# A change to a kernel

A Trainium2 kernel in raw Bass. Each change is traced through the code before it is run; then its result is given, and at the end why.

## The inputs

From the reference program:

~~~python
D_MODEL = 1024
BATCH = 1
SEQ = 256
DEPTH = 1
GRID_W = 64
CTX_LEN = 256
DN_HEADS = 8
DN_HEAD_DIM = 128
DN_WIDTH = DN_HEADS * DN_HEAD_DIM
SHORT_CONV = 5
CHUNK = 64
POOL_GROUPS = 4
POOL_WINDOWS = (2, 4, 8, 16)
POOL_WIDTH = D_MODEL
POOL_GROUP_DIM = POOL_WIDTH // POOL_GROUPS
D_MIX = DN_WIDTH + POOL_WIDTH
PROJ_SIZES = (3 * DN_WIDTH, 4 * DN_HEADS, DN_WIDTH, POOL_WIDTH, POOL_WIDTH)
D_PROJ = sum(PROJ_SIZES)
PROJ_SPLITS = tuple(int(s) for s in np.cumsum(PROJ_SIZES)[:-1])
EPS = 1e-6
DEPTH_2 = 2
N_MIXERS = 2
N_A = (DEPTH_2 + 1) // 2
N_B = DEPTH_2 // 2
N_MOD = 9
D_FF = 2816
CONV_DIM = D_MODEL
CONV_W = 3
MLA_HEADS = 8
QK_NOPE = 128
QK_ROPE = 64
QK_HEAD = QK_NOPE + QK_ROPE
V_HEAD = 128
Q_LORA = 256
KV_LORA = 128
ROPE_BASE = 10000.0
QK_SCALE = QK_HEAD ** -0.5
Q_BLOCK = 128
_drawn_inputs = setup_inputs
def setup_inputs(seed=0):
    out = dict(first_inputs(seed))
    for name, value in second_inputs(seed + 1).items():
        if name != "x":
            out[name + "_2"] = value
    return out
def setup_inputs(seed=0):
    import zlib
    import numpy as np
    out = dict(_drawn_inputs(seed))
    spreads = {}
    factors = {'b_mod': 4.547,
     'ctx_2': 4.112,
     'mla_g_qa_2': 8.0,
     'mla_g_kva_2': 6.451,
     'mla_g_q_2': 8.0,
     'mla_g_k_2': 8.0}
    for name, (base, spread) in spreads.items():
        noise = np.random.default_rng([zlib.crc32(name.encode()), seed]).standard_normal(out[name].shape)
        drawn = base * np.exp(spread * noise) if base else spread * noise
        out[name] = __import__('jax').numpy.asarray(drawn.astype(out[name].dtype))
    for name, factor in factors.items():
        out[name] = (out[name] * factor).astype(out[name].dtype)
    return out
~~~

## The kernel

This version passes the check below. Parts that the changes do not touch are left out, as marked.

~~~python
from contextlib import ExitStack
import numpy as np
import concourse.bass as bass
from concourse import mybir
F32 = mybir.dt.float32
F32R = mybir.dt.float32r
ACT = mybir.ActivationFunctionType
ALU = mybir.AluOpType
AX_X = mybir.AxisListType.X
P = 128
D = 1024
KT = D // P
# ... lines 13 to 16 left out
FT = FF // P
HALF = FT // 2
# ... lines 19 to 23 left out
NOPE, ROPE = 128, 64
QK_HEAD = NOPE + ROPE
TILES_PER_CHUNK = 8
CHUNK = TILES_PER_CHUNK * P
RING = 3
# ... lines 29 to 32 left out
CH_OUT = CH_IN + N_IN
N_OUT = 16
N_FFN = 2 * (2 * HALF + HALF * KT // TILES_PER_CHUNK)
CH_FFN = [CH_OUT + N_OUT, 0, 0, 0]
CH_SC = CH_FFN[0] + N_FFN
N_SC = 32
CH_FFN[1] = CH_SC + N_SC
CH_FFN[2] = CH_FFN[1] + N_FFN
CH_MLA = CH_FFN[2] + N_FFN
N_MLA = 17
CH_FFN[3] = CH_MLA + N_MLA
N_CHUNKS = CH_FFN[3] + N_FFN
AHEAD = 2
N_STREAM = N_CHUNKS + AHEAD + 1
# ... lines 47 to 57 left out
def late_plan():
    ups = [("up", h, f) for h in range(2) for f in range(HALF)]
    downs = [("down", h, d) for h in range(2) for d in range(KT)]
    first = [slot for slot in ups[0:8] for _ in range(2)]
    second = [ups[10]] * 2 + downs[0:8] + [slot for slot in ups[HALF:HALF + 3] for _ in range(2)]
    third = [slot for slot in ups[HALF + 5:2 * HALF] for _ in range(2)] + [downs[8]] * 2 + [downs[9]] * 2
    short = [ups[10]] * 2 + downs[0:6]
    slots, g = {}, LATE_GROUP0
    for n, plan in ((0, (first, second, third)), (1, (first, second, third)), (2, (first, short))):
# ... lines 67 to 130 left out
FFN_FIRST, SC_FIRST, IN_FIRST, OUT_FIRST, MLA_FIRST = 4, 6, 4, 6, 4
def mark_plan():
    stages = {}
    before = [0] * (N_CHUNKS + 1)
    groups_before = {}
    count = groups = 0
    def stage(name, first_chunk, sizes):
# ... lines 138 to 140 left out
        tile = first_chunk * TILES_PER_CHUNK
        for n in sizes:
            if n == MOVING_CHUNK:
                before[tile // TILES_PER_CHUNK] = count
                tile += TILES_PER_CHUNK
# ... lines 146 to 151 left out
            for j in range(turn.k):
                for _ in range(turn.groups):
                    if tile % TILES_PER_CHUNK == 0:
                        before[tile // TILES_PER_CHUNK] = count
                    tile += 1
                    if tile % TILES_PER_CHUNK == 0 or j == turn.k - 1:
# ... lines 158 to 165 left out
    for n in range(4):
        if n == 1:
            stage("sc", CH_SC, [Together(SC_FIRST, 8)] + [8] * (32 - SC_FIRST))
        if n == 3:
            stage("mla", CH_MLA, [Together(MLA_FIRST, 8)] + [2] * 12 + [1] * 8 + [MOVING_CHUNK] + [8] * 8)
        for half in range(2):
            stage(("ffn", n, half), CH_FFN[n] + half * N_FFN // 2,
                  [Together(FFN_FIRST, 8)] + [8] * (2 * HALF - FFN_FIRST) + [HALF] * KT)
    before[N_CHUNKS] = count
    return before, stages, groups_before
CHUNK_BEFORE, GROUP_DONE, GROUPS_BEFORE = mark_plan()
def two_block_kernel(nc, stream, modstream, tokens, ctx2, conds, cols_in, consts_in, rope_tab, count_in, out):
# ... lines 178 to 191 left out
    w_raw = sb("w_raw", [P, RING, CHUNK])
    w_hi = sb("w_hi", [P, RING, CHUNK], F32R)
    w_lo = sb("w_lo", [P, RING, CHUNK], F32R)
# ... lines 195 to 258 left out
    with Scope() as s:
# ... lines 260 to 262 left out
        with Scope() as s2:
            g_hi = s2("g_hi", [P, HALF, T], F32R)
            g_lo = s2("g_lo", [P, HALF, T], F32R)
# ... lines 266 to 290 left out
    raw_full = [sem(f"raw_full{i}") for i in range(RING)]
# ... lines 292 to 301 left out
    w_hi_ready = sem("w_hi_ready")
    w_lo_ready = sem("w_lo_ready")
# ... lines 304 to 346 left out
    def load_chunk(sp, i, slot):
        sp.dma_start(w_raw[:, slot, :], stream[i]).then_inc(raw_full[slot], 16)
    def mod_where(p):
        g, q = p // MOD_PARTS, p % MOD_PARTS
        return (g, q // 2, q % 2) if g < MOD_GROUPS - 1 else (g, q, 0)
    def mod_buffer(p):
        if p < MOD_EARLY:
            return mod_raw[:, p % 3, :], mod_full[p % 3], 16 * (p // 3 + 1)
        n, slot = divmod(p - MOD_EARLY, RECUR_RING)
        return mod_raw[:, slot, :], recur_full[slot], 16 * (n + 1)
    def load_mod(sp, p):
        g, k, half = mod_where(p)
        room, full, _ = mod_buffer(p)
        sp.dma_start(room, modstream[g * MOD_PARTS + 2 * k + half]).then_inc(full, 16)
    def load_late(sp, q):
        g, half, k = LATE_ORDER[q]
        if q >= LATE_RING:
            sp.wait_ge(late_used, q - LATE_RING + 1)
        sp.dma_start(late[:, q % LATE_RING, :], modstream[g * MOD_PARTS + 2 * k + half]).then_inc(late_full[q % LATE_RING], 16)
    def stream_loads(sp, first, last):
        while first < last and first % RING:
            sp.wait_ge(w_lo_ready, first - RING + 1)
            load_chunk(sp, first, first % RING)
            first += 1
        rounds = (last - first) // RING
        if rounds > 0:
            with sp.Fori(0, rounds) as r:
                for s_ in range(RING):
                    sp.wait_ge(w_lo_ready, r * RING + (first + s_ - RING + 1))
                    load_chunk(sp, r * RING + (first + s_), s_)
            first += rounds * RING
        while first < last:
            sp.wait_ge(w_lo_ready, first - RING + 1)
            load_chunk(sp, first, first % RING)
            first += 1
    IN_LOADS = N_IN + AHEAD + 1
    def sp_program(sp):
        sp.dma_start(cond[:], conds[:]).then_inc(cond_in, 16)
        for m in range(3):
            load_mod(sp, m)
        sp.dma_start(h[:], tokens[:]).then_inc(tokens_in, 16)
        sp.dma_start(cols[:], cols_in[:]).then_inc(const_in, 16)
        sp.dma_start(consts[:, 0:2, :], consts_in[:, 0:2, :]).then_inc(const_in, 16)
        for m in range(3, MOD_EARLY):
            sp.wait_ge(mod_used, m - 2)
            load_mod(sp, m)
        for i in range(RING):
            load_chunk(sp, i, i)
        sp.dma_start(consts[:, 2:, :], consts_in[:, 2:, :]).then_inc(masks_in, 16)
        sp.dma_start(inv_cnt[:], count_in[:]).then_inc(masks_in, 16)
        stream_loads(sp, RING, IN_LOADS)
        sp.wait_ge(normed, KT)
        sp.dma_start(h[:, :, L:T], ctx2[:]).then_inc(ctx2_in, 16)
        sp.wait_ge(mod_used, MOD_EARLY)
        for r in range(MOD_LATE - MOD_EARLY):
            if r >= RECUR_RING:
                sp.wait_ge(mod_used, MOD_EARLY + r - RECUR_RING + 1)
            load_mod(sp, MOD_EARLY + r)
            if r == 2:
                for i in range(IN_LOADS, IN_LOADS + RING):
                    sp.wait_ge(w_lo_ready, i - RING + 1)
                    load_chunk(sp, i, i % RING)
        sp.wait_ge(d_o, 8)
        at, q = IN_LOADS + RING, 0
        for n in range(3):
            for half in range(2):
                first = CH_FFN[n] + half * HALF_CHUNKS
                for place in [("up", f, 2 * f + 3) for f in range(HALF)] \
                        + [("down", d, 2 * HALF + HALF * d // TILES_PER_CHUNK + 3) for d in range(KT)]:
                    parts = LATE_SLOTS.get((n, place[0], half, place[1]), ())
                    if parts:
                        stream_loads(sp, at, first + place[2] + 1)
                        at = first + place[2] + 1
                    for _ in parts:
                        load_late(sp, q)
                        q += 1
        assert q == len(LATE_ORDER)
        stream_loads(sp, at, N_STREAM)
    def low_half(pool, i, slot):
        pool.wait_ge(w_hi_ready, i + 1)
# ... lines 427 to 444 stand in the diff
        nc.tensor.matmul(out_ap, wl, hi, start=start, stop=False)
        nc.tensor.matmul(out_ap, wh, hi, start=False, stop=False)
        if before_low is not None:
            before_low()
        return nc.tensor.matmul(out_ap, wh, lo, start=False, stop=stop)
    def linear(pe, key, sizes, first_chunk, rhs, width, group0=0, chunk_off=0, group_off=0,
               before=None, after=None):
        tile = first_chunk * TILES_PER_CHUNK
        first = group0
        for n in sizes:
            turn = n if isinstance(n, Together) else Together(1, n)
            for k in range(turn.k):
                for e in range(first, first + turn.groups):
                    g = GROUPS_BEFORE[key] + e
                    if k == 0 and g >= BANKS:
                        pe.wait_ge(groups_read, g - BANKS + 1 + group_off)
                    if tile % TILES_PER_CHUNK == 0:
                        pe.wait_ge(w_lo_ready, tile // TILES_PER_CHUNK + 1 + chunk_off)
                    before_low = before(e, k) if before is not None else None
                    hi, lo = rhs(e, k)
                    w = width(e) if callable(width) else width
                    last = product3(pe, bank[g % BANKS][:, 0:w], tile, hi, lo, k == 0, k == turn.k - 1,
                                    before_low)
                    tile += 1
                    if tile % TILES_PER_CHUNK == 0 or k == turn.k - 1:
                        last.then_inc(linear_done, 1)
            first += turn.groups
            if after is not None:
                for e in range(first - turn.groups, first):
                    after(e)
    def mod_part(pe, p):
        g, k, half = mod_where(p)
        room, full, count = mod_buffer(p)
        pe.wait_ge(full, count)
        if p % MOD_PARTS == 0 and g:
            pe.wait_ge(mod_copied, g)
        for jj in range(2):
            j = 2 * half + jj
            which = 0 if g * MOD_COLS + j * 512 < 3 * D else 1
            last = nc.tensor.matmul(bank[MOD_BANK][32 * j:32 * j + 32, :], cond[:, which, k, :],
                                    room[:, jj * 512:(jj + 1) * 512],
                                    start=(k == 0), stop=(k == KT - 1))
        last.then_inc(mod_used, 1)
    def mod_turn(pe, g, b=MISC_BANK):
        pe.wait_ge(mod_copied, g + 1)
        if g:
            pe.wait_ge(mod_ready, g)
        for t in range(4):
            last = nc.tensor.transpose(bank[b][:, t * P:(t + 1) * P], mod_row[:, t * P:(t + 1) * P],
                                       C(Const.IDENT))
        last.then_inc(mod_turned, 1)
    def late_sum(pe, g):
        pe.wait_ge(late_used, LATE_LAST[g])
        pe.wait_ge(mod_copied, g)
        for j in range(4 if g < MOD_GROUPS - 1 else 2):
            for c in range(2):
                last = nc.tensor.matmul(bank[MOD_BANK][32 * j:32 * j + 32, :], col(Cols.SEL + 7 - c, 32),
                                        late_acc[:, c, j, :], start=(c == 0), stop=(c == 1))
        last.then_inc(late_summed, 1)
    late_next = [0]
    def dve_late(dve, *slot):
        for g, half, k in LATE_SLOTS.get(slot, ()):
            q = late_next[0]
            late_next[0] += 1
            dve.wait_ge(late_full[q % LATE_RING], 16 * (q // LATE_RING + 1))
            if q:
                dve.wait_ge(late_used, q)
            if half == k == 0 and g > LATE_GROUP0:
                dve.wait_ge(late_summed, g - LATE_GROUP0)
            part = late[:, q % LATE_RING, :]
            for c in range(2):
                acc = late_acc[:, c, 2 * half:2 * half + 2, :].rearrange("p a b -> p (a b)")
                if k == 0:
                    last = nc.vector.tensor_scalar(acc, part, cond[:, 1, k, c:c + 1], None, ALU.mult)
                else:
                    last = nc.vector.scalar_tensor_tensor(acc, part, cond[:, 1, k, c:c + 1], acc, ALU.mult, ALU.add)
            last.then_inc(late_used, 1)
    def act_mod_copy(act, g):
        if g < LATE_GROUP0:
            act.wait_ge(mod_used, MOD_PARTS * (g + 1))
# ... lines 525 to 583 left out
    def dve_norm(dve, i, m, width):
# ... lines 585 to 587 left out
        def low(k):
            dve.wait_ge(norm_hi, KT * i + k + 1)
            shift = NORMS[i][1]
            for c, s_ in sides(width):
                last = nc.vector.scalar_tensor_tensor(n_lo[:, k, s_], nt[:, k % 2, s_],
                                                      mods[:, shift + k, c:c + 1],
                                                      n_hi[:, k, s_].bitcast(F32), ALU.add, ALU.subtract)
            last.then_inc(normed, 1)
        for k in range(KT):
            if k >= 2:
                dve.wait_ge(normed, KT * i + k - 1)
            for c, s_ in sides(width):
                last = nc.vector.scalar_tensor_tensor(nt[:, k % 2, s_], h[:, k, s_],
                                                      gains[:, i, k, c:c + 1], bank[MISC_BANK][:, s_],
# ... lines 602 to 613 left out
    def act_norm(act, i, m, width):
# ... lines 615 to 617 left out
        for k in range(KT):
            act.wait_ge(scaled, KT * i + k + 1)
            for c, s_ in sides(width):
                last = nc.scalar.activation(n_hi[:, k, s_], nt[:, k % 2, s_], ACT.Identity,
                                            bias=mods[:, shift + k, c:c + 1])
            last.then_inc(norm_hi, 1)
    def dve_square(dve, k, s_):
        if k == 0:
            step(nc.vector.tensor_tensor(sq_acc[:, s_], h[:, 0, s_], h[:, 0, s_], ALU.mult))
            return
        square = nc.vector.tensor_tensor(nt[:, k % 2, s_], h[:, k, s_], h[:, k, s_], ALU.mult)
# ... lines 629 to 632 left out
        ins = nc.vector.tensor_tensor(sq_acc[:, s_], sq_acc[:, s_], nt[:, k % 2, s_], ALU.add)
# ... lines 634 to 639 left out
    def split_ahead(act, i, chunk_off=0, mark_off=0, turn_off=0):
        c = i + AHEAD
        act.wait_ge(raw_full[c % RING], 16 * (c // RING + 1) + turn_off)
        if i >= 1:
            act.wait_ge(linear_done, CHUNK_BEFORE[i] + mark_off)
        nc.scalar.copy(w_hi[:, c % RING, :], w_raw[:, c % RING, :]).then_inc(w_hi_ready, 1)
# ... lines 646 to 720 left out
        before = pe_operands(pe, 0)
# ... lines 722 to 861 left out
    def dve_in(dve):
# ... lines 863 to 886 left out
        def u_low(ui):
            dve.wait_ge(u_hi_ready, ui + 1)
            nc.vector.tensor_tensor(u_lo[:, ui % 4, :], boxr[:, ui % 2].rearrange("p r c -> p (r c)"),
                                    u_hi[:, ui % 4, :].bitcast(F32), ALU.subtract).then_inc(u_lo_ready, 1)
# ... lines 891 to 904 left out
        for ui in range(8):
# ... lines 906 to 939 left out
            for r in range(ROWS):
                ins = nc.vector.scalar_tensor_tensor(r_[:, r], r_[:, r], 1.0 / counts[r], u[:, r, 8:8 + GRID_W],
                                                     ALU.mult, ALU.subtract)
# ... lines 943 to 959 left out
        for z in range(8):
# ... lines 961 to 974 left out
            if z == 6:
# ... lines 976 to 984 left out
                nc.vector.tensor_tensor(e_tail[:], tot[:], cum[:], ALU.subtract).then_inc(cum_ready, 1)
# ... lines 986 to 1004 left out
    MOD_SLOTS = {"first": 2, "last": 2}
# ... lines 1006 to 1039 left out
    def pe_recur(pe):
# ... lines 1041 to 1047 left out
        def four(fn, s_):
            for j in range(4):
                last = fn(j)
            last.then_inc(s_, 1)
# ... lines 1052 to 1128 left out
        def inverse(r):
# ... lines 1130 to 1137 left out
            some_mods(r, "first")
# ... lines 1139 to 1241 left out
    def act_recur(act):
# ... lines 1243 to 1269 left out
        for r, (step_, hg) in enumerate(ROUNDS):
# ... lines 1271 to 1273 left out
            mods_copied(r, "first")
# ... lines 1275 to 1372 left out
    def dve_recur(dve):
# ... lines 1374 to 1426 left out
        def state_sum(r, side):
# ... lines 1428 to 1435 left out
            for j in range(4):
                last = nc.vector.scalar_tensor_tensor(
                    st[:, j], st[:, j], e_tot[:, t, gc.start + j:gc.start + j + 1], b4(b0 + 2)[:, j],
                    ALU.mult, ALU.subtract)
# ... lines 1440 to 1449 left out
        for r, (step_, hg) in enumerate(ROUNDS):
# ... lines 1451 to 1458 left out
            turned_groups(r, "first")
# ... lines 1460 to 1478 left out
            for n, d, t, hs, b0, gc in batches:
                w = W[d]
                dve.wait_ge(p_rhs, n + 1)
                if step_:
                    dve.wait_ge(g_ks, n - 3)
                    for j in range(4):
                        last = nc.vector.scalar_tensor_tensor(
                            w["rhs"][:, j], b4(b0 + 2)[:, j], be_cum[:, t, gc.start + j:gc.start + j + 1],
                            w["rhs"][:, j], ALU.mult, ALU.subtract)
# ... lines 1488 to 1503 left out
            turned_groups(r, "last")
# ... lines 1505 to 1589 left out
    def dve_out(dve):
# ... lines 1591 to 1593 left out
        for i in range(4):
            dve.wait_ge(y_hi_ready, i + 1)
            nc.vector.tensor_tensor(y_pair(y_lo, i), y_pair(y_pool, i), y_pair(y_hi, i).bitcast(F32),
                                    ALU.subtract).then_inc(y_lo_ready, 1)
# ... lines 1598 to 1600 left out
        def out_low(i):
            dve.wait_ge(y_hi_ready, 5 + i)
            nc.vector.tensor_tensor(y_pair(y_lo, 4 + i), o_pairs[i], y_pair(y_hi, 4 + i).bitcast(F32),
                                    ALU.subtract).then_inc(y_lo_ready, 1)
# ... lines 1605 to 1634 left out
    HALF_CHUNKS, HALF_GROUPS = N_FFN // 2, 2 * HALF + KT
# ... lines 1636 to 1644 left out
    def halves(eng, n, body):
        if n == 3:
            with eng.Fori(0, 2) as half:
# ... lines 1648 to 1651 left out
    def pe_ffn(pe, n):
        i, m, _, hid0 = FFNS[n]
        w, key, first = ffn_width(n), ("ffn", n, 0), CH_FFN[n]
        pe_norm(pe, m, w, summed=n > 0)
        operands = pe_operands(pe, i)
        def body(half):
# ... lines 1658 to 1664 left out
            def before_up(g, k):
                late(g, k)
                return operands(g, k)
            def before_down(g, k):
                late(g, k)
                if g == 2 * HALF:
                    pe.wait_ge(hid_lo, half * HALF + (hid0 + k + 1))
            linear(pe, key, [Together(FFN_FIRST, KT)] + [KT] * (2 * HALF - FFN_FIRST), first,
                   lambda g, k: (n_hi[:, k, 0:w], n_lo[:, k, 0:w]), w,
                   chunk_off=half * HALF_CHUNKS, group_off=half * HALF_GROUPS, before=before_up)
            linear(pe, key, [HALF] * KT, first + 2 * HALF, lambda g, k: (g_hi[:, k, 0:w], g_lo[:, k, 0:w]), w,
                   group0=2 * HALF, chunk_off=half * HALF_CHUNKS, group_off=half * HALF_GROUPS, before=before_down)
        halves(pe, n, body)
    def finished(chunk, together):
        return [] if chunk < together - 1 else list(range(together)) if chunk == together - 1 else [chunk]
    def act_ffn(act, n):
        i, m, _, hid0 = FFNS[n]
        w, key = ffn_width(n), ("ffn", n, 0)
        g0 = GROUPS_BEFORE[key]
        act_norm(act, i, m, w)
        def late(half, g):
            if n < 3 and (n, half, g) in LATE_COPY:
                act_mod_copy(act, LATE_COPY[n, half, g])
        def body(half):
            def high(f):
                act.wait_ge(groups_read, half * HALF_GROUPS + (g0 + 2 * f + 2))
                nc.scalar.copy(g_hi[:, f, 0:w], prod[:, f % 2, 0:w]).then_inc(hid_hi, 1)
            for j in range(HALF_CHUNKS):
                for g in finished(j, FFN_FIRST):
                    f = g // 2
                    if g >= 2 * HALF or g % 2:
                        continue
                    act.wait_ge(linear_done, half * MARKS + GROUP_DONE[key][g])
                    late(half, g)
                    if f >= 2:
                        act.wait_ge(groups_read, half * HALF_GROUPS + (g0 + 2 * f - 2))
                    nc.scalar.activation(silu[:, f % 2, 0:w], bank[(g0 + g) % BANKS][:, 0:w],
                                         ACT.Silu).then_inc(gate_ready, 1)
                    if f:
                        high(f - 1)
                split_ahead(act, CH_FFN[n] + j + 1, mark_off=half * MARKS,
                            turn_off=half * (16 * HALF_CHUNKS // RING))
                if j == 2 * HALF - 1:
                    high(HALF - 1)
                if j >= 2 * HALF and (j - 2 * HALF) * TILES_PER_CHUNK % HALF < TILES_PER_CHUNK:
                    late(half, 2 * HALF + (j - 2 * HALF) * TILES_PER_CHUNK // HALF)
        halves(act, n, body)
    def dve_residual(dve, key, g_first, gate, w, d, mark_off=0, group_off=0, squares=True):
        g = GROUPS_BEFORE[key] + g_first + d
        dve.wait_ge(linear_done, mark_off + GROUP_DONE[key][g_first + d])
        for c, s_ in sides(w):
            last = nc.vector.scalar_tensor_tensor(h[:, d, s_], bank[g % BANKS][:, s_], gates[:, gate, d, c:c + 1],
                                                  h[:, d, s_], ALU.mult, ALU.add)
        last.then_inc(groups_read, 1)
        if squares:
            dve.wait_ge(groups_read, group_off + (g + 1))
            dve_square(dve, d, slice(0, w))
    def dve_ffn(dve, n):
        i, m, gate, hid0 = FFNS[n]
        w, key = ffn_width(n), ("ffn", n, 0)
        g0 = GROUPS_BEFORE[key]
        dve_norm(dve, i, m, w)
        squares = n < 3
        steps = SQUARE_STEPS if squares else 0
        def late(half, g, what, at):
            if n == 3:
                return
            if (n, half, g) in LATE_BIAS:
                dve_mod_bias(dve, LATE_BIAS[n, half, g])
                if LATE_LAST[LATE_BIAS[n, half, g]] == LATE_ENDS[n]:
                    dve.wait_ge(mod_ready, LATE_BIAS[n, half, g] + 1)
                    for which in LATE_USES[n][0]:
                        step(dve_gain(dve, which))
                    for which in LATE_USES[n][1]:
                        step(dve_gate(dve, which))
            dve_late(dve, n, what, half, at)
        def body(half):
            if n == 3:
                dve_loop[0] = half * steps
            def low(f):
# ... lines 1745 to 1751 stand in the diff
                if f >= 2:
                    dve.wait_ge(hid_lo, half * HALF + (hid0 + f - 1))
                nc.vector.tensor_tensor(prod[:, f % 2, 0:w], silu[:, f % 2, 0:w], bank[g % BANKS][:, 0:w],
                                        ALU.mult).then_inc(groups_read, 2)
                if f:
                    low(f - 1)
# ... lines 1758 to 1763 stand in the diff
        halves(dve, n, body)
        dve_loop[0] = 0
        if n == 3:
            assert dve_count[0] - before == steps
            dve_count[0] += steps
    def pe_sc(pe):
        i, m, _, hid0 = SC
        pe_norm(pe, m, T)
        linear(pe, "sc", [Together(SC_FIRST, KT)] + [KT] * (24 - SC_FIRST), CH_SC,
               lambda g, k: (n_hi[:, k, :], n_lo[:, k, :]), T,
               before=pe_operands(pe, i))
        def before(g, k):
            if g == 24:
                pe.wait_ge(hid_lo, hid0 + k + 1)
        linear(pe, "sc", [KT] * KT, CH_SC + 24, lambda g, k: (g_hi[:, k, :], g_lo[:, k, :]), T, group0=24,
               before=before)
    def act_sc(act):
        i, m, _, hid0 = SC
        g0 = GROUPS_BEFORE["sc"]
        act_norm(act, i, m, T)
        def high(ct):
            act.wait_ge(groups_read, g0 + 3 * ct + 3)
            nc.scalar.copy(g_hi[:, ct, :], prod[:, ct % 2, :]).then_inc(hid_hi, 1)
        for j in range(N_SC):
            for g in finished(j, SC_FIRST):
                ct = g // 3
                if g >= 24 or g % 3:
                    continue
                act.wait_ge(linear_done, GROUP_DONE["sc"][g])
                if ct >= 2:
                    act.wait_ge(groups_read, g0 + 3 * ct - 4)
                nc.scalar.copy(silu[:, ct % 2, :], bank[(g0 + g) % BANKS][:]).then_inc(gate_ready, 1)
                if ct:
                    high(ct - 1)
            split_ahead(act, CH_SC + j + 1)
            if j == 23:
                high(KT - 1)
    def dve_sc(dve):
        i, m, gate, hid0 = SC
        g0 = GROUPS_BEFORE["sc"]
        dve_norm(dve, i, m, T)
        step(nc.vector.memset(sc_pad[:], 0.0))
        conv_view = sc_conv[:].rearrange("p (a t) -> p a t", a=2)
        def low(ct):
            dve.wait_ge(hid_hi, hid0 + ct + 1)
            nc.vector.tensor_tensor(g_lo[:, ct, :], prod[:, ct % 2, :], g_hi[:, ct, :].bitcast(F32),
                                    ALU.subtract).then_inc(hid_lo, 1)
        for ct in range(KT):
            dve.wait_ge(gate_ready, hid0 + ct + 1)
            dve.wait_ge(linear_done, GROUP_DONE["sc"][3 * ct + 1])
            nc.vector.tensor_tensor(sc_pad[:, ct % 2, :, 1:1 + L],
                                    silu[:, ct % 2, :].rearrange("p (a t) -> p a t", a=2),
                                    bank[(g0 + 3 * ct + 1) % BANKS][:].rearrange("p (a t) -> p a t", a=2),
                                    ALU.mult).then_inc(groups_read, 2)
            dve.wait_ge(groups_read, g0 + 3 * ct + 2)
            for tap in range(3):
                src, wt = sc_pad[:, ct % 2, :, tap:tap + L], col(Cols.SC_CONV + 3 * ct + tap)
                if tap == 0:
                    step(nc.vector.tensor_scalar(conv_view, src, wt, None, ALU.mult))
                else:
                    step(nc.vector.scalar_tensor_tensor(conv_view, src, wt, conv_view, ALU.mult, ALU.add))
            dve.wait_ge(linear_done, GROUP_DONE["sc"][3 * ct + 2])
            if ct >= 2:
                dve.wait_ge(hid_lo, hid0 + ct - 1)
            nc.vector.tensor_tensor(prod[:, ct % 2, :], sc_conv[:], bank[(g0 + 3 * ct + 2) % BANKS][:],
                                    ALU.mult).then_inc(groups_read, 1)
            if ct:
                low(ct - 1)
        low(KT - 1)
        for d in range(KT):
            dve_residual(dve, "sc", 24, gate, T, d)
    l_sq, l_summed, l_ms, l_rs, l_scaled, l_hi, l_lo = (
        sem(f"lora_{n}") for n in ("sq", "summed", "ms", "rs", "scaled", "hi", "lo"))
    h_sq, h_sq_used, h_summed, h_ms, h_rs, h_scaled = (
        sem(f"head_{n}") for n in ("sq", "sq_used", "summed", "ms", "rs", "scaled"))
    rope_t, rope_turned, rope_done = (sem(f"rope_{n}") for n in ("t", "turned", "done"))
    s_ready, s_max, s_exp, s_norm, s_turned, s_copied, s_out, s_out_hi, s_out_lo = (
        sem(f"att_{n}") for n in ("scores", "max", "exp", "norm", "turned", "copied", "out", "out_hi", "out_lo"))
    h_bc = sem("head_bc")
    q_raw = probs_t
# ... lines 1844 to 1850 left out
    def pe_mla(pe):
# ... lines 1852 to 1856 left out
        linear(pe, "mla", [Together(MLA_FIRST, KT)], CH_MLA,
# ... lines 1858 to 1871 left out
        linear(pe, "mla", [2] * 12, CH_MLA + 4, lambda g, k: (c_hi[:, k, 0:L], c_lo[:, k, 0:L]), L, group0=UQ,
# ... lines 1873 to 1878 left out
        linear(pe, "mla", [1] * 8, CH_MLA + 7, lambda g, k: (c_hi[:, 2, :], c_lo[:, 2, :]), T, group0=UK,
# ... lines 1880 to 1898 left out
        chunk = CH_MLA + 8
        pe.wait_ge(w_lo_ready, chunk + 1)
        for vi in range(8):
# ... lines 1902 to 1905 left out
            w_h, w_l = (w[:, chunk % RING, half * 512:(half + 1) * 512] for w in (w_hi, w_lo))
# ... lines 1907 to 1971 left out
        linear(pe, "mla", [KT] * KT, CH_MLA + 9, lambda g, k: (n_hi[:, k, 0:L], n_lo[:, k, 0:L]), L, group0=WO,
               before=wait_out)
    def act_mla(act):
# ... lines 1975 to 1981 left out
        for j in range(3):
            split_ahead(act, CH_MLA + j + 1)
# ... lines 1984 to 1992 left out
        for j in range(3):
            split_ahead(act, CH_MLA + 4 + j)
# ... lines 1995 to 1998 left out
        split_ahead(act, CH_MLA + 7)
        for g in range(8):
            read(UK + g, k_nope[:, g, :], T)
        split_ahead(act, CH_MLA + 8)
# ... lines 2003 to 2029 left out
        for j in range(9):
            split_ahead(act, CH_MLA + 9 + j)
    def dve_mla(dve):
# ... lines 2033 to 2046 left out
        def latent_scale(n, w, parts):
# ... lines 2048 to 2051 left out
            for j in parts:
                dve.wait_ge(l_hi, j + 1)
                nc.vector.tensor_tensor(c_lo[:, j, 0:w], lat[j], c_hi[:, j, 0:w].bitcast(F32),
                                        ALU.subtract).then_inc(l_lo, 1)
# ... lines 2056 to 2100 left out
        for j in range(4):
# ... lines 2102 to 2105 left out
            for e in range(2):
                s_ = slice(e * ROPE, (e + 1) * ROPE)
                last = nc.vector.tensor_tensor(q_rope[s_, 2 * j + e, :], q_raw[s_, j, :],
                                               r_[s_, e * L:(e + 1) * L], ALU.mult)
            last.then_inc(h_scaled, 1)
        for hd in range(HEADS):
# ... lines 2112 to 2114 left out
            s_ = slice(hd % 2 * ROPE, (hd % 2 + 1) * ROPE)
            nc.vector.tensor_tensor(k_rope[s_, hd // 2, :], kr_rot[s_, :], r_[s_, :], ALU.mult).then_inc(h_scaled, 1)
# ... lines 2117 to 2130 left out
        def out_low(hd):
            dve.wait_ge(s_out_hi, hd + 1)
            nc.vector.tensor_tensor(n_lo[:, hd, 0:L], bank[6 + hd % 2][:, 0:L], n_hi[:, hd, 0:L].bitcast(F32),
                                    ALU.subtract).then_inc(s_out_lo, 1)
# ... lines 2135 to 2142 left out
    def store(sp):
        for d in range(KT):
            sp.wait_ge(groups_read, GROUPS_BEFORE[("ffn", 3, 1)] + 2 * HALF + d + 1)
# ... lines 2146 to 2195 left out
def _chunks(tiles):
    t = np.concatenate([x.reshape(-1, P, P) for x in tiles])
    return t.reshape(-1, TILES_PER_CHUNK, P, P).transpose(0, 2, 1, 3).reshape(-1, P, CHUNK)
def _together(tiles, n):
    return np.concatenate([x.reshape(-1, P, P) for x in (tiles[:n].swapaxes(0, 1), tiles[n:])])
def lay_out(i):
# ... lines 2202 to 2209 left out
    first = np.concatenate([_tiles(ab), _tiles(wk)])
    tail = {"u": _tiles(wu), "z_dn": _tiles(wz), "z_pool": _tiles(wzp), "pool": pool.reshape(2, 8, P, P)}
    seq = [_together(first, IN_FIRST), _tiles(wv), _tiles(wq)] + [tail[kind][n] for kind, n in IN_TAIL]
    seq.append(_together(_tiles(i["w_out"][0])[:, OUT_ORDER], OUT_FIRST))
    def ffn(layer, n):
        t1, t3 = _tiles(i["ffn_w1_2"][layer, n]), _tiles(i["ffn_w3_2"][layer, n])
        t2 = _tiles(i["ffn_w2_2"][layer, n])
        for half in range(2):
            a = slice(half * HALF, (half + 1) * HALF)
            seq.append(_together(np.stack([t1[a], t3[a]], axis=1).reshape(2 * HALF, KT, P, P), FFN_FIRST))
# ... lines 2220 to 2234 left out
    seq.append(np.zeros(((N_STREAM - N_CHUNKS) * TILES_PER_CHUNK, P, P), f))
    stream = _chunks(seq)
    assert stream.shape[0] == N_STREAM
# ... lines 2238 to 2308 left out
~~~

## The check

Each version is built for the chip and then run in the instruction-level simulator with its race detector on. The run must end, and the outputs must be finite and agree with the reference within bounds. A version can fail by a data race, a semaphore race, a deadlock, NaN or inf, wrong values, a read of memory that it has not written, or a refusal by the build. The simulator fills memory that was never written with NaN and refuses most reads of bytes that still belong to an earlier tile. The race detector takes semaphore waits and drains, with what follows from them, as order. Queue order serves between TensorE's matmuls and transposes, except in the row-tile case below; on another engine it does not order a compute instruction's write after an earlier compute instruction's read, whatever the distance. It also counts as data races, when nothing orders them, two engines on one PSUM bank and 32-partition quadrant, reads included; two matmuls from different row tiles of one tiling mode into one bank and quadrant; and two Pool instructions in which different Q7 cores both read or both write the same 16 partitions, the cores being counted from each operand's start partition. A wait on an engine's compute instruction covers its earlier compute instructions. Most reads of SBUF or PSUM bytes last written under another tensor's name are refused, padding included.

## Change 1, to the kernel above

~~~diff
--- before.py
+++ after.py
@@ -427,18 +427,27 @@
         nc.gpsimd.tensor_tensor(w_lo[:, slot, :], w_raw[:, slot, :], w_hi[:, slot, :].bitcast(F32),
                                 ALU.subtract).then_inc(w_lo_ready, 1)
     def low_halves(pool, first, last):
+        pool.wait_ge(w_lo_ready, first)
         with pool.Fori(0, (last - first) // RING) as r:
             for s_ in range(RING):
-                low_half(pool, r * RING + (first + s_), s_)
+                low_half(pool, r * RING + (first + s_), (first + s_) % RING)
+        for i in range(last - (last - first) % RING, last):
+            low_half(pool, i, i % RING)
+    def dve_low_half(dve, i):
+        dve.wait_ge(w_hi_ready, i + 1)
+        nc.vector.tensor_tensor(w_lo[:, i % RING, :], w_raw[:, i % RING, :], w_hi[:, i % RING, :].bitcast(F32),
+                                ALU.subtract).then_inc(w_lo_ready, 1)
     def pool_program(pool):
         before_recur = N_IN + AHEAD + 1
+        with pool.Fori(0, before_recur // RING) as r:
+            for s_ in range(RING):
+                low_half(pool, r * RING + s_, s_)
         assert before_recur % RING == 0
-        low_halves(pool, 0, before_recur)
         pool_recur(pool)
         pool_out(pool)
-        low_halves(pool, before_recur, N_STREAM)
-        for i in range(N_STREAM - N_STREAM % RING, N_STREAM):
-            low_half(pool, i, i % RING)
+        low_halves(pool, before_recur, CH_FFN[0] + RING)
+        low_halves(pool, CH_SC + RING, CH_FFN[1] + RING)
+        low_halves(pool, CH_MLA + RING, N_STREAM)
     def product3(pe, out_ap, tile, hi, lo, start, stop, before_low=None):
         slot, j = tile // TILES_PER_CHUNK % RING, tile % TILES_PER_CHUNK
         wh, wl = w_hi[:, slot, j * P:(j + 1) * P], w_lo[:, slot, j * P:(j + 1) * P]
@@ -1745,7 +1754,16 @@
                 dve.wait_ge(hid_hi, half * HALF + (hid0 + f + 1))
                 nc.vector.tensor_tensor(g_lo[:, f, 0:w], prod[:, f % 2, 0:w], g_hi[:, f, 0:w].bitcast(F32),
                                         ALU.subtract).then_inc(hid_lo, 1)
+            chunk = [0]
+            def low_halves_to(j):
+                if n < 3:
+                    while chunk[0] <= j:
+                        dve_low_half(dve, CH_FFN[n] + half * HALF_CHUNKS + chunk[0] + RING)
+                        chunk[0] += 1
+            if n < 3 and half == 0:
+                dve.wait_ge(w_lo_ready, CH_FFN[n] + RING)
             for f in range(HALF):
+                low_halves_to(max(2 * f + 1, FFN_FIRST - 1))
                 g = g0 + 2 * f + 1
                 dve.wait_ge(gate_ready, half * HALF + (hid0 + f + 1))
                 dve.wait_ge(linear_done, half * MARKS + GROUP_DONE[key][2 * f + 1])
@@ -1758,6 +1776,7 @@
                 late(half, 2 * f + 1, "up", f)
             low(HALF - 1)
             for d in range(KT):
+                low_halves_to(2 * HALF + (HALF * d + HALF - 1) // TILES_PER_CHUNK)
                 dve_residual(dve, key, 2 * HALF, gate, w, d, half * MARKS, half * HALF_GROUPS, squares)
                 late(half, 2 * HALF + d, "down", d)
         before = dve_count[0]
~~~

### Trace

1. The diff, in order.
 - `low_halves`: adds `pool.wait_ge(w_lo_ready, first)`, takes the slot from `(first + s_) % RING`, and adds a tail loop.
 - New `dve_low_half`: VectorE reads `w_raw` and `w_hi`, writes `w_lo`, and increments `w_lo_ready`.
 - `pool_program`: the first loop is written out, and the later single range becomes three ranges.
 - `dve_ffn`: a `chunk` counter and `low_halves_to`, with a wait on `w_lo_ready` at half 0 for n < 3.
 - `low_halves_to(max(2 * f + 1, FFN_FIRST - 1))` stands before each up product, and another call before each `dve_residual`.

2. Constants. D_FF = 2816 gives FT = 22 and HALF = 11. N_FFN = 2 * (22 + 11) = 66 and HALF_CHUNKS = 33. N_SC = 32, N_MLA = 17, RING = 3, AHEAD = 2, FFN_FIRST = 4.

3. Does every chunk get a low half exactly once?
 - The first Pool loop covers 0 to N_IN + 2; the retained assert says N_IN + 3 is a multiple of 3.
 - With CH_IN = 0, as the passing code's ranges imply, CH_FFN[0] = N_IN + 16. The next range then holds 16 chunks: five rounds and a tail of one.
 - The range from CH_SC + 3 to CH_FFN[1] + 3 holds 32: ten rounds and a tail of two.
 - The range from CH_MLA + 3 to N_STREAM holds 17 + 66 = 83: 27 rounds and a tail of two.
 - VectorE takes CH_FFN[n] + 3 to CH_FFN[n] + 68 for n = 0, 1, 2. Per half the last call is `22 + (77 + 10) // 8` = 32, so it covers 33 chunks, and two halves make 66.
 - The ranges meet without gap or overlap, and r * RING does not move the slot.

4. Can increments of `w_lo_ready` from two engines mix? VectorE waits for `w_lo_ready` >= CH_FFN[n] + 3 before its first increment of a stage. Pool waits for CH_SC + 3 and CH_MLA + 3 before its next range. Each handover is a wait on the full count of the other engine, so the increments form one chain and the semaphore stays unambiguous.

5. Is the new VectorE access to the ring ordered?
 - `dve.wait_ge(w_hi_ready, i + 1)` follows ScalarE's copy of chunk i, which itself waited on `raw_full`. This covers the reads of `w_raw` and `w_hi`.
 - The old `w_lo` slot was read by TensorE for chunk i - 3. `split_ahead` waits on `linear_done` at `CHUNK_BEFORE` before that copy, so those reads are finished.
 - SP reloads `w_raw` only after `w_lo_ready` reaches the chunk RING earlier.
 - All operands are SBUF fp32 or float32r at the same start partition, the operands the Pool form had. VectorE may read and write them. The memory order closes.

6. Progress is the remaining matter, since VectorE now holds the low halves in its own in-order stream. The Trainium skill describes each engine as having its own instruction stream, synchronized only through semaphores, and VectorE's queue as strict FIFO. A wait therefore blocks everything behind it on that engine. The question is whether VectorE ever waits for a `w_hi` copy that ScalarE issues only after a later VectorE instruction.

7. Entry to feed-forward stage n = 0, half 0, with B = CH_FFN[0]. Chunks B, B+1 and B+2 have low halves from Pool. VectorE passes `dve.wait_ge(w_lo_ready, B + 3)` and enters f = 0. The call is `low_halves_to(max(1, 3))`, that is `low_halves_to(3)`. It issues `dve_low_half` for B+3, B+4, B+5 and B+6 before the product of f = 0. The last waits for `w_hi_ready` >= B + 7.

8. Which ScalarE step makes copy B+6? `split_ahead(act, CH_FFN[n] + j + 1, ...)` handles `c = i + AHEAD` = B + j + 3, so j = 3 makes B+6. The preceding stage ended at B+2, which agrees with Pool's range ending at B + 3.
 - j = 0: `finished(0, 4)` is empty. The copy of B+3 follows TensorE's use of B, and VectorE makes the low half of B+3.
 - j = 1 and j = 2: also empty. B+4 and B+5 are copied as TensorE finishes B+1 and B+2, and VectorE makes their low halves.
 - TensorE then runs B+3, which closes groups 0 to 3 of `Together(4, 8)`.

9. ScalarE at j = 3: `finished(3, 4)` is [0, 1, 2, 3], and this loop runs before the `split_ahead` of that trip.
 - g = 0 gives f = 0: the SiLU writes `silu[:, 0]` and increments `gate_ready`; `if f` is false.
 - g = 1 is skipped.
 - g = 2 gives f = 1: the SiLU writes `silu[:, 1]`, then `high(f - 1)` is `high(0)`.
 - `high(0)` executes `act.wait_ge(groups_read, ... (g0 + 2 * f + 2))`, that is g0 + 2.

10. Who raises `groups_read` to g0 + 2? The up product of f = 0, `nc.vector.tensor_tensor(prod[:, f % 2, 0:w], ...).then_inc(groups_read, 2)`. It is also the write of `prod[:, 0]` that `high(0)` copies. Earlier stages account for g0 groups, as TensorE's `g - BANKS + 1 + group_off` wait counts them. This product stands after `low_halves_to(3)` in VectorE's stream.

11. The cycle: VectorE waits for `w_hi_ready` >= B + 7 before product 0. ScalarE reaches the copy of B+6 only after `high(0)`, and `high(0)` needs product 0. TensorE can go on with B+4 and B+5, whose low halves exist, but its marks free neither wait. SP's load of B+6 needs only the low half of B+3, so the data is present and does not help. No other line of the stage increments either semaphore.

12. Would later trips close? At f = 1 the target is still 3. At f = 2 it is 5, and ScalarE's trip 4 waits only on product 1, already issued; trip 5 has no group to read. At f = 10 the target is 21, and `high(9)` in trip 20 waits on product 9, issued. The fault is confined to f = 0, where the `max` raises the target from 1 to 3, but every schedule meets it there.

13. Weighing: coverage, semaphore handover and ring hazards close. The stop at the first feed-forward stage is certain and comes before any output. The forecast is a deadlock between VectorE and ScalarE, with VectorE held on `w_hi_ready` and ScalarE on `groups_read`.

Verdict before the run: it deadlocks (chance of passing: 3 in 100).

### Result

The version deadlocked.

~~~text
DeadlockException: Deadlock detected!
simulate(): machine quiescent with 7 timeline(s) still parked — deadlock:
  Core 0: ACT waits for DVE, DVE waits for ACT.
  The program has branches, so an instruction said to be still to come may never run.
  Core 0: ACT is stuck at I-15276 (TensorCopy, kernel.py:1700): groups_read (Sem124) is 65 and must be >= 67. DVE I-18562 (TensorTensor, kernel.py:1772) would add 2, but comes 2 instructions after I-18559, where DVE is stuck; 196 more instructions would add to it.
  Core 0: DVE is stuck at I-18559 (TensorTensor, kernel.py:438): w_hi_ready (Sem121) is 73 and must be >= 74. ACT I-15279 (TensorCopy, kernel.py:654) would add 1, but comes 2 instructions after I-15276, where ACT is stuck; 276 more instructions would add to it.
  Core 0: PE is stuck at I-6149 (EventSemaphore, just before kernel.py:454): groups_read (Sem124) is 65 and must be >= 66. ACT I-16447 (TensorCopy, kernel.py:2000) would add 1, but comes 750 instructions after I-15276, where ACT is stuck; 196 more instructions would add to it.
  Core 0: SP is stuck at I-253 (DMACopy, kernel.py:365): late_used (Sem127) is 0 and must be >= 1. DVE I-18565 (TensorScalarPtr, kernel.py:527) would add 1, but comes 4 instructions after I-18559, where DVE is stuck; 119 more instructions would add to it.
  Core 0: PL is stuck at I-1212 (RegisterMove, just before kernel.py:427): w_lo_ready (Sem122) is 73 and must be >= 136. DVE I-18559 (TensorTensor, kernel.py:438) would add 1, but DVE is stuck at it; 204 more instructions would add to it.
~~~

## Trying a fix

Steps 7 to 11 found this. DVE needs `w_hi_ready` 74 for B+6 = 73; ACT's `high(0)` needs `groups_read` 67 = g0 + 2. The target at f = 0 must stop at trip 2, `FFN_FIRST - 2`; B+6 then follows product 0, in both halves.

~~~diff
--- before.py
+++ after.py
@@ -1764,5 +1764,5 @@
                 dve.wait_ge(w_lo_ready, CH_FFN[n] + RING)
             for f in range(HALF):
-                low_halves_to(max(2 * f + 1, FFN_FIRST - 1))
+                low_halves_to(max(2 * f + 1, FFN_FIRST - 2))
                 g = g0 + 2 * f + 1
                 dve.wait_ge(gate_ready, half * HALF + (hid0 + f + 1))
~~~

At f = 0 VectorE makes B+3 to B+5, whose copies need no product, then product 0 frees `high(0)` and the copy of B+6 wanted at f = 1. Coverage stays 33 chunks per half. The risk is a second cycle in the down part: the end chunk of group d also holds the start of group d + 1, where TensorE's left-out late hooks could wait for VectorE's late work. Passing is likelier than not. Chance of passing: 70 in 100.

The patched version passed the check.

The run confirms that a target of 2 at f = 0 breaks the cycle and that the feared cycle in the down part does not occur; the patched version was not run on a chip. The patch cures the fault and keeps VectorE's low halves, giving up only that of B+6 ahead of product 0. "must stop at trip 2" is an upper limit: a plain `2 * f + 1` would stop at trip 1.

## Why change 1 failed

The rule that decides the case is the strict FIFO that the Trainium skill gives for ScalarE and VectorE: a blocked wait also holds back the later instruction that would release the other engine.

Before the change the low halves stood in Pool's stream, so VectorE reached the first up product without waiting for the copy of B+6.

A chip would hang too (not run): the Trainium skill, on the page Debugging Trainium Hangs, names unsatisfiable semaphore waits as a cause.

The trace in hindsight. The forecast of a deadlock was right, and steps 7 to 10 decided it.

Step 11 is false in "No other line of the stage increments either semaphore": `dve_residual` has `last.then_inc(groups_read, 1)`. It comes later on the blocked VectorE, so the cycle stands. Step 11 also says that SP's load of B+6 "needs only the low half of B+3, so the data is present", which is not shown: `sp_program` places that load behind the `load_late` calls of f = 0 and f = 1, and the message has SP parked in `load_late` on `late_used`. Whether B+6 was loaded depends on `LATE_RING`, which is left out; ScalarE is stuck before that copy either way.

Step 3 took CH_IN = 0 and step 8 the copies up to B+2 from left-out lines. The message's 73 and 136 both give B = 67 and bear out step 8, but they do not show `CH_IN` itself: 73 is B + 6, and 136 is 67 + 66 + 3, Pool's wait for `CH_SC + RING`.

To carry over. When work with a wait is moved ahead of an instruction on an in-order engine, check on every trip, a first one with its own bound included, that nothing which the wait depends on needs that instruction first.
